# A change to a kernel

A Trainium2 kernel in raw Bass. Each change is traced through the code before it is run; then its result is given, and at the end why.

## The inputs

From the reference program:

~~~python
D_MODEL = 1024
BATCH = 1
SEQ = 256
DEPTH = 2
HGRN_HEADS = 8
HGRN_EXPAND = 128
HGRN_VDIM = 128
HGRN_KEY_WIDTH = HGRN_HEADS * HGRN_EXPAND
HGRN_VAL_WIDTH = HGRN_HEADS * HGRN_VDIM
HGRN_SCALE = HGRN_EXPAND ** -0.5
CHUNK = 64
F_MIN = 1e-6
CONV_CH = D_MODEL
CONV_K = 3
D_FF = 2816
N_EXPERTS = 8
TOP_K = 2
EPS = 1e-6
N_DENSE = (DEPTH + 1) // 2
N_MOE = DEPTH // 2
IN_SPLITS = (HGRN_KEY_WIDTH, HGRN_KEY_WIDTH, HGRN_VAL_WIDTH, HGRN_VAL_WIDTH,
             CONV_CH, CONV_CH, CONV_CH, D_MODEL, D_MODEL)
IN_WIDTH = sum(IN_SPLITS)
N_BRANCH = 4
BRANCH_W = 256
GM_GROUPS = 4
GM_CHUNK = 128
GM_GD = BRANCH_W // GM_GROUPS
POOL_WINDOWS = (2, 4, 8, 16)
POOL_GD = BRANCH_W // len(POOL_WINDOWS)
ATT_HEADS = 4
ATT_HD = BRANCH_W // ATT_HEADS
IDX_HEADS = 4
IDX_HD = 32
TOPK_MAX = 256
Q_BLOCK = 128
REL_BUCKETS = 32
REL_MAX_DIST = 128
CONV_K_2 = 31
IN_COLS = 2 * BRANCH_W + 4 * BRANCH_W + IDX_HEADS * IDX_HD + IDX_HD + IDX_HEADS + 2 * BRANCH_W + N_BRANCH * D_MODEL
def setup_inputs(seed=0):
    out = dict(first_inputs(seed))
    for name, value in second_inputs(seed + 1).items():
        if name != "x":
            out[name + "_2"] = value
    return out
def setup_inputs(seed=0):
    import zlib
    import numpy as np
    out = dict(_drawn_inputs(seed))
    spreads = {}
    factors = {'lower_bounds': 2.685, 'gm_v_g_2': 3.052, 'conv_ln_b_2': 4.691, 'conv_b_2': 3.182}
    for name, (base, spread) in spreads.items():
        noise = np.random.default_rng([zlib.crc32(name.encode()), seed]).standard_normal(out[name].shape)
        drawn = base * np.exp(spread * noise) if base else spread * noise
        out[name] = __import__('jax').numpy.asarray(drawn.astype(out[name].dtype))
    for name, factor in factors.items():
        out[name] = (out[name] * factor).astype(out[name].dtype)
    return out
~~~

## The kernel

This version passes the check below. Parts that the changes do not touch are left out, as marked.

~~~python
from contextlib import ExitStack, contextmanager
import numpy as np
import concourse.bass as bass
from concourse import mybir
F32 = mybir.dt.float32
F32R = mybir.dt.float32r
U8 = mybir.dt.uint8
I32 = mybir.dt.int32
ALU = mybir.AluOpType
ACT = mybir.ActivationFunctionType
AX = mybir.AxisListType.X
P = 128
S = 256
NT = S // P
D = 1024
KT = D // P
# ... lines 17 to 23 left out
CW = 512
# ... lines 25 to 30 left out
HALF = SLAB // 2
# ... lines 32 to 49 left out
class Tiles:
# ... lines 51 to 53 left out
        self.made, self.count, self.events, self.known = {}, {}, {}, known
# ... lines 55 to 59 left out
    def up(self, name, event=None, n=1):
        s = self.prefix + name
        self.count[s] = self.count.get(s, 0) + n
        if event:
            self.events[event] = (s, self.count[s])
        return self.sem(s), n
    def at(self, event):
        s, v = self.known.get(event, (None, 1)) if self.known is not None else ("first_pass", 1)
        assert s, event
        return self.sem(s), v
    def now(self, name):
        s = self.prefix + name
        return self.sem(s), self.count[s]
# ... lines 73 to 89 left out
    def memory(self):
# ... lines 91 to 93 left out
        self.XH = self.sb("XH", [P, KT, S], F32R)
        self.XL = self.sb("XL", [P, KT, S], F32R)
# ... lines 96 to 115 left out
        self.Z, self.GH, self.GL, self.SG, self.GN, self.GH_, self.GL_ = (z[n] for n in ("Z", "GH", "GL", "SG", "GN", "GH_", "GL_"))
        self.SG_, self.GN_, self.XEH, self.XEL, self.PM, self.PT, self.YH = (z[n] for n in ("SG_", "GN_", "XEH", "XEL", "PM", "PT", "YH"))
        self.LT, self.CVH, self.CVL = z["LT"], z["CVH"], z["CVL"]
        self.YL, self.GB, self.mo, self.Z2, self.HP, self.CA, self.CB, self.QT = (z[n] for n in ("YL", "GB", "mo", "Z2", "HP", "CA", "CB", "QT"))
        self.KTT, self.QI, self.LG, self.SCO, self.WRK, self.m8 = (z[n] for n in ("KTT", "QI", "LG", "SCO", "WRK", "m8"))
        self.X = self.sb("X", [P, NT, D])
        self.XN = self.sb("XN", [P, NT, D])
# ... lines 123 to 147 left out
        self.ident = self.sb("ident", [P, P])
# ... lines 149 to 152 left out
        self.ps = self.stack.enter_context(self.nc.psum_tensor("ps", [P, 8, CW], F32))
# ... lines 154 to 162 left out
    def seg(self, s):
        return self.Z[:, s * SEG:(s + 1) * SEG].rearrange("p (g t c) -> p g t c", g=2, t=NT)
    def conv_out(self):
        return self.Z[:, SCU * SEG:(SCU + 1) * SEG].rearrange("p (n c) -> p n c", c=S)
    def conv_in(self, n):
        at = (SQ if n % 2 == 0 else SF) * SEG
        return self.Z[:, at:at + 2 * CW].rearrange("p (i c) -> p i c", i=2)
    def head(self, s, h):
        at = s * SEG + (h // 4) * (NT * CW) + (h % 4) * P
        return self.Z[:, at:at + CW + P].rearrange("p (a c) -> p a c", c=P)[:, 0:5:4, :]
    def decays(self, b):
        return self.XN[:].rearrange("p t (l c) -> p t l c", l=8) if b == 0 else self.E1[:]
# ... lines 175 to 177 left out
    def skewed(self, h, t):
        at = S - P * t
        return self.skew[h, at:at + P * (2 * S - 1)].rearrange("(p l) -> p l", p=P)[:, 0:S]
class Engine:
    def __init__(self, eng, k):
# ... lines 183 to 188 stand in the diff
        return (self.n + self.shift) % RAW
    @contextmanager
    def again(self):
        kept = self.n
        self.n, self.shift, self.limit = 0, MOE_BASE, NE * FF_SLABS + LEAD
# ... lines 194 to 196 left out
def first_groups(l):
    return [(SF, 0), (SF, 1), (SQ, 0), (SQ, 1), (SV, 0), (SV, 1)]
def first_event(l, s, g):
    return f"m{l}.{'fvq'[s]}{g}"
UP, OVER = (2, 3, 6, 7), (4, 5, 6, 7)
# ... lines 202 to 207 stand in the diff
def probs(k):
    return k.XN[:].rearrange("p t d -> p (t d)").rearrange("p (s h q) -> p s h q", s=2, h=4)
def flat(v):
    return v.rearrange("p a b -> p (a b)")
class Sync(Engine):
    def slabs(self, upto, base=0):
        sp, k = self.eng, self.k
        while self.n < upto:
# ... lines 216 to 218 left out
            for h in range(2):
                part = slice(h * HALF, (h + 1) * HALF)
                sp.dma_start(k.raw[:, slot, part], k.a["W"][base + self.n, :, part]).then_inc(k.of(f"land{slot}{h}"), 16)
            self.n += 1
    def program(self):
        sp, k = self.eng, self.k
        for t in range(NT):
            for h in range(2):
                part = slice(h * CW, (h + 1) * CW)
                sp.dma_start(k.X[:, t, part], k.a["x"][t * P:(t + 1) * P, part]).then_inc(*k.up(f"d_x{t}{h}", f"x{t}{h}", 16))
# ... lines 229 to 239 left out
        for t in range(NT):
            sp.wait_ge(*k.at(f"g21p.out{t}1"))
            sp.dma_start(k.out[t * P:(t + 1) * P, :], k.X[:, t, :]).then_inc(*k.up("d_out", "stored", 16))
        sp.wait_ge(*k.at("stored"))
class Scalar(Engine):
    def hi(self, count=1):
        act, k = self.eng, self.k
        for _ in range(count):
            if self.n == self.limit:
                return
            slot, at = self.slot(), self.place_of()
            if self.n >= RING:
                act.wait_ge(k.of("pe_slab"), self.n - RING + 1)
            for h in range(2):
                part = slice(h * HALF, (h + 1) * HALF)
                act.wait_ge(k.of(f"land{at}{h}"), 16 * (self.n // RAW + 1))
                act.activation(k.whi[:, slot, part], k.raw[:, at, part], ACT.Copy).then_inc(*k.up("act_hi"))
            self.n += 1
    def turned(self, tag, gain, n=KT, at=0, bank0=0, into=None):
        act, k = self.eng, self.k
        for b in range(n // 2):
            bank, j = k.ps[:, bank0 + b, :], at + 2 * b
            act.wait_ge(*k.at(f"{tag}.tp{b}"))
            if gain is None:
                act.activation((into or k.XH)[:, j:j + 2, :], bank.rearrange("p (a b) -> p a b", a=2), ACT.Copy).then_inc(*k.up("act_split", f"{tag}{b}.h"))
                continue
            act.activation(k.XH[:, j, :], bank[:, 0:S], ACT.Copy, scale=gain(2 * b))
            act.activation(k.XH[:, j + 1, :], bank[:, S:], ACT.Copy, scale=gain(2 * b + 1)).then_inc(*k.up("act_split", f"{tag}{b}.h"))
    def split_tile(self, tag, t, gain):
        act, k = self.eng, self.k
# ... lines 270 to 277 stand in the diff
        self.eng.activation(k.rooted, k.eps, ACT.Sqrt)
    def norm_in(self, tag, gain):
        act, k = self.eng, self.k
        self.split_tile(tag, 0, gain)
        if self.finish:
            self.finish(1)
            self.finish = None
        self.hi()
        self.early = 0 if tag == "m0.n" else 1
        self.split_tile(tag, 1, gain)
        for t in range(NT):
            act.activation(k.XN[:, t, :], k.X[:, t, :], ACT.Square, accum_out=k.ss[:, t:t + 1]).then_inc(*k.up("act_step"))
        act.wait_ge(*k.now("act_step"))
        act.activation(k.rsin, k.ss, ACT.Sqrt, scale=1.0 / D, bias=k.eps).then_inc(*k.up("act_step", f"{tag}.rms"))
    def hi_pair(self):
        self.hi(2 - self.early)
        self.early = 0
    def first_group(self, l, n):
        act, k = self.eng, self.k
        T, (s, g) = f"m{l}.", first_groups(l)[n]
# ... lines 298 to 301 left out
        if s == SF:
# ... lines 303 to 306 left out
            if g == 0:
                act.wait_ge(*k.now("act_step"))
# ... lines 309 to 315 left out
    def late_group(self, T, it, j):
        act, k = self.eng, self.k
        n = 3 * it + j
        bank = 2 * (n % 2)
# ... lines 320 to 322 left out
        act.activation(to[:, 1], src[:, 1], ACT.Copy, scale=k.rsin[:, 1:2]).then_inc(*k.up("act_evac", f"{T}ev{j}.{it}"))
    def head_inputs(self, T, it):
        act, k = self.eng, self.k
        for b in range(2):
# ... lines 327 to 332 left out
            act.activation(k.LFH[:, b], k.head(SF, 2 * it + b), ACT.Copy).then_inc(*k.up("act_split", f"{T}lfh{b}.{it}"))
# ... lines 334 to 336 left out
            act.activation(stage[:, 0, 2:4, :], k.head(SQ, 2 * it + b), ACT.Copy, scale=HGRN_SCALE).then_inc(*k.up("act_split", f"{T}qs{b}.{it}"))
    def head_turned(self, T, it):
        act, k = self.eng, self.k
        for b in range(2):
            act.wait_ge(*k.at(f"{T}tq{b}.{it}"))
            act.activation(k.KQ[:, b], k.ps[:, 4 + b, :], ACT.Copy).then_inc(*k.up("act_evac", f"{T}kq{b}.{it}"))
# ... lines 343 to 349 left out
    def head_cross(self, T, it):
        act, k = self.eng, self.k
        for b in range(2):
# ... lines 353 to 355 left out
            act.activation(k.SC[:, b], k.ps[:, 4 + b, 0:P], ACT.Copy).then_inc(*k.up("act_split", f"{T}sx{b}.{it}"))
    def head_out(self, T, it):
        act, k = self.eng, self.k
        for b in range(2):
            h = 2 * it + b
            act.wait_ge(*k.at(f"{T}av{b}.{it}"))
            act.activation(k.head(SV, h), k.ps[:, 6 + b, 0:2 * P].rearrange("p (t c) -> p t c", t=NT), ACT.Copy).then_inc(*k.up("act_step"))
            for t in range(NT):
                col = 8 * (h // 4) + 4 * t + h % 4
                act.wait_ge(*k.now("act_step"))
                act.activation(k.SC[:, b], k.ps[:, 6 + b, t * P:(t + 1) * P], ACT.Square, accum_out=k.oss[:, col:col + 1]).then_inc(*k.up("act_step", f"{T}o{b}.{it}"))
    def conv_turned(self, T, n, bank):
# ... lines 368 to 371 left out
        act.activation(k.conv_in(n), k.ps[:, bank:bank + 2, :], ACT.Copy).then_inc(*k.up("act_evac", f"{T}c{n}.in"))
    def conv_split(self, T, g):
        act, k = self.eng, self.k
        act.wait_ge(*k.at(f"{T}c{2 * g + 1}.y"))
        act.activation(k.CVH[:, 4 * g:4 * g + 4, :], k.conv_out()[:, 4 * g:4 * g + 4, :], ACT.Copy).then_inc(*k.up("act_split", f"{T}cv{g}.h"))
    def mixer1(self, l):
        act, k = self.eng, self.k
        T = f"m{l}."
# ... lines 380 to 382 left out
        for n in range(6):
            self.hi_pair()
            self.first_group(l, n)
            if n == 0:
                act.wait_ge(*k.at(T + "lbs"))
                act.wait_ge(*k.at(T + "n.rms"))
                act.activation(flat(k.XN[:]), flat(k.ps[:, 4:8, :]), ACT.Copy).then_inc(*k.up("act_split", T + "lbd"))
# ... lines 390 to 436 left out
    def gate(self, T, g, tiles, norm):
# ... lines 438 to 453 left out
    def up(self, T, tiles, norm=None, after_first=None):
        for g in range(FF_GROUPS):
            self.hi_pair()
            if g:
                self.turn(T, g - 1, tiles)
            self.gate(T, g, tiles, norm)
            if g < NT and after_first:
                after_first(g)
    def down(self, T, tiles, between=None):
# ... lines 463 to 493 left out
    def distances(self, g):
# ... lines 495 to 498 left out
        act.activation(k.RB[:].rearrange("p t h l -> p (t h l)").rearrange("p (h l) -> p h l", h=4), k.ps[:, 4:8, :], ACT.Copy).then_inc(*k.up("act_step", "distc"))
    def experts(self, T):
# ... lines 501 to 503 left out
        for e in range(NE):
# ... lines 505 to 508 left out
            act.activation(k.YH[:], flat(k.ps[:, 4:6, :]), ACT.Copy, scale=k.gslot).then_inc(*k.up("act_split", f"{U}.yh"))
    def moe(self):
# ... lines 511 to 527 left out
        for t in range(NT):
            act.wait_ge(*k.at("x.end_dve" if t else "x.end_dve0"))
            act.activation(k.XN[:, t, :], k.X[:, t, :], ACT.Square, accum_out=k.ss[:, t:t + 1]).then_inc(*k.up("act_step"))
            act.wait_ge(*k.now("act_step"))
            act.activation(k.rs[:, t:t + 1], k.ss[:, t:t + 1], ACT.Sqrt, scale=1.0 / D, bias=k.eps).then_inc(*k.up("act_step", f"fin.rms{t}"))
    def post(self, T, t, ready, src, junk):
# ... lines 534 to 536 left out
        act.wait_ge(*k.at(f"{ready}{t}"))
        act.activation(junk, src(t), ACT.Square, accum_out=k.ss[:, t:t + 1]).then_inc(*k.up("act_step", f"{T}.ss{t}"))
        act.wait_ge(*k.now("act_step"))
        act.activation(k.rs[:, t:t + 1], k.ss[:, t:t + 1], ACT.Sqrt, scale=1.0 / D, bias=k.eps).then_inc(*k.up("act_step", f"{T}.rms{t}"))
# ... lines 541 to 547 left out
    def wide_group(self, T, n):
        act, k = self.eng, self.k
        g, src = ORDER2[n], k.ps[:, 2 * (n % 2):2 * (n % 2) + NT, :]
        Z = k.Z2[:].rearrange("p (n t c) -> p n t c", t=NT, c=CW)
# ... lines 552 to 570 left out
    def mixer2(self, l):
        act, k = self.eng, self.k
        T = f"x{l}m."
        ps, pc, sm, rs = k.ps, k.pc2, k.small, k.rsin
        HP, CA, CB, QT, KTT, QI = k.HP, k.CA, k.CB, k.QT, k.KTT, k.QI
        Z = k.Z2[:].rearrange("p (n t c) -> p n t c", t=NT, c=CW)
# ... lines 577 to 586 left out
        self.early = 0
# ... lines 588 to 600 left out
        act.activation(QI[:], ps[:, 4, :].rearrange("p (c t) -> p c t", c=2), ACT.Copy).then_inc(*k.up("act_evac", T + "qi"))
# ... lines 602 to 609 left out
        act.activation(HP[:, :, 30:], ps[:, 4, :].rearrange("p (c t) -> p c t", c=2), ACT.Copy).then_inc(*k.up("act_evac", T + "hp"))
# ... lines 611 to 614 left out
        act.activation(KTT[:], ps[:, 7, :].rearrange("p (c t) -> p c t", c=2), ACT.Copy).then_inc(*k.up("act_evac", T + "tc"))
# ... lines 616 to 619 left out
        for t in range(NT):
            act.activation(CB[:, 1, :], V[:, t, :], ACT.Square, accum_out=ss[:, t:t + 1]).then_inc(*k.up("act_step"))
            act.wait_ge(*k.now("act_step"))
# ... lines 623 to 632 left out
        act.activation(CB[:], ps[:, 5, :].rearrange("p (c t) -> p c t", c=2), ACT.Copy).then_inc(*k.up("act_evac", T + "gout"))
# ... lines 634 to 638 left out
        act.activation(DT, ps[0:64, 5, :].rearrange("p (a b) -> p a b", a=2), ACT.Copy).then_inc(*k.up("act_evac", T + "dt0"))
# ... lines 640 to 642 left out
        act.activation(DT, ps[0:64, 5, :].rearrange("p (a b) -> p a b", a=2), ACT.Copy).then_inc(*k.up("act_evac", T + "dt1"))
# ... lines 644 to 646 left out
        for c in range(2):
            act.activation(HP[:, c, 0:S], ps[:, 7, c * S:(c + 1) * S], ACT.Copy, scale=pc[:, 96 + c:97 + c]).then_inc(*k.up("act_evac", T + "plout"))
# ... lines 649 to 651 left out
        act.wait_ge(*k.at(T + "o"))
        act.activation(QT[:], ps[:, 6, :].rearrange("p (c t) -> p c t", c=2), ACT.Copy).then_inc(*k.up("act_evac", T + "aout"))
        for n, (done, src) in enumerate(((T + "conv", CA[:]), (T + "gout", CB[:]), (T + "plout", HP[:, :, 0:S]), (T + "aout", QT[:]))):
            act.wait_ge(*k.at(done))
            if n == 0:
# ... lines 657 to 664 stand in the diff
    def program(self):
        act, k = self.eng, self.k
        act.wait_ge(*k.at("ones1"))
        self.root_table()
        self.hi()
# ... lines 670 to 680 left out
class Vector(Engine):
    def lo(self, count=1):
        dve, k = self.eng, self.k
        for _ in range(count):
            if self.n == self.limit:
                return
            slot, at = self.slot(), self.place_of()
            for h in range(2):
                part = slice(h * HALF, (h + 1) * HALF)
                dve.wait_ge(k.of("act_hi"), 2 * self.n + h + 1)
                dve.tensor_tensor(k.wlo[:, at, part], k.raw[:, at, part], k.whi[:, slot, part], ALU.subtract).then_inc(*k.up("dve_lo"))
            self.n += 1
    def step(self, ins, event=None):
        ins.then_inc(*self.k.up("dve_step", event))
        self.eng.wait_ge(*self.k.now("dve_step"))
    def turned(self, tag, gain, n=KT, at=0, bank0=0, into=None):
        dve, k = self.eng, self.k
        XH, XL = into or (k.XH, k.XL)
        for b in range(n // 2):
            bank, j = k.ps[:, bank0 + b, :], at + 2 * b
            dve.wait_ge(*k.at(f"{tag}{b}.h"))
            if gain is None:
                dve.tensor_tensor(XL[:, j:j + 2, :], bank.rearrange("p (a b) -> p a b", a=2), XH[:, j:j + 2, :], ALU.subtract).then_inc(*k.up("dve_split", f"{tag}{b}.l"))
                continue
            dve.scalar_tensor_tensor(out=k.XL[:, j, :], in0=bank[:, 0:S], scalar=gain(2 * b), in1=k.XH[:, j, :], op0=ALU.mult, op1=ALU.subtract)
            dve.scalar_tensor_tensor(out=k.XL[:, j + 1, :], in0=bank[:, S:], scalar=gain(2 * b + 1), in1=k.XH[:, j + 1, :], op0=ALU.mult,
                                     op1=ALU.subtract).then_inc(*k.up("dve_split", f"{tag}{b}.l"))
    def rest_tile(self, tag, t, gain):
        dve, k = self.eng, self.k
# ... lines 710 to 718 stand in the diff
            self.finish(0)
        self.rest_tile(tag, 0, gain)
        added = tag in ("f0n", "m1.n", "e.n")
        if added:
            self.finish(1)
# ... lines 724 to 728 left out
        self.rest_tile(tag, 1, gain)
    def norm_in(self, tag, gain):
        dve, k = self.eng, self.k
        self.rest_tiles(tag, gain)
        dve.wait_ge(*k.at(f"{tag}.rms"))
        dve.reciprocal(k.rsin, k.rsin).then_inc(*k.up("dve_step", f"{tag}.rs"))
    def add(self, T, t, ready, src):
        dve, k = self.eng, self.k
        dve.wait_ge(*k.at(f"{ready}{t}"))
        for h in range(2):
            x = k.X[:, t, h * CW:(h + 1) * CW]
            dve.tensor_tensor(x, src(t)[:, h, :], x, ALU.add).then_inc(*k.up("dve_x", f"{T}{t}{h}"))
    def lower_bounds(self, T, l):
# ... lines 742 to 746 left out
        dve.tensor_tensor(e, a, both, ALU.subtract).then_inc(*k.up("dve_step", T + "lbe"))
        dve.wait_ge(*k.at(T + "lbx"))
        self.step(dve.tensor_tensor(s, e[:, 0], e[:, 1], ALU.add))
# ... lines 750 to 757 left out
        if l == 0:
            dve.wait_ge(*k.at("ident"))
        for n in range(2 * KT):
            d = dve.tensor_scalar(diag[:, n, :], k.ident[:], k.small[:, 104 + n:105 + n], None, ALU.mult)
        d.then_inc(*k.up("dve_step", T + "diag"))
    def forget(self, T, l, g):
# ... lines 764 to 772 left out
        dve.tensor_scalar(f, f, F_MIN, None, ALU.max).then_inc(*k.up("dve_step", T + "kn"))
    def head_rest(self, T, it):
        dve, k = self.eng, self.k
        for b in range(2):
            dve.wait_ge(*k.at(f"{T}lfh{b}.{it}"))
            dve.tensor_tensor(k.LFL[:, b], k.head(SF, 2 * it + b), k.LFH[:, b], ALU.subtract).then_inc(*k.up("dve_split", f"{T}lfl{b}.{it}"))
# ... lines 779 to 814 left out
    def conv3(self, T, l, n):
# ... lines 816 to 820 left out
        pair = [(2 * n + i, k.conv_in(n)[:, i, :]) for i in range(2)]
# ... lines 822 to 829 left out
    def conv_rest(self, T, g):
        dve, k = self.eng, self.k
        at = slice(4 * g, 4 * g + 4)
        dve.wait_ge(*k.at(f"{T}cv{g}.h"))
        dve.tensor_tensor(k.CVL[:, at, :], k.conv_out()[:, at, :], k.CVH[:, at, :], ALU.subtract).then_inc(*k.up("dve_split", f"{T}cv{2 * g + 1}.l"))
    def mixer1(self, l):
        dve, k = self.eng, self.k
        T = f"m{l}."
        c0, ps, pc = l * LCOLS, k.ps, k.pcols
# ... lines 839 to 844 left out
        if l == 0:
# ... lines 846 to 848 left out
            dve.tensor_copy(k.masks[:], k.mask_load[:]).then_inc(*k.up("dve_step", "masks"))
# ... lines 850 to 885 left out
        dve.tensor_tensor(YB[:, 0], ps[:, 0:2, :], k.seg(SGB)[:, 0], ALU.mult).then_inc(*k.up("dve_step", T + "b.ev0"))
# ... lines 887 to 891 left out
        dve.tensor_tensor(YB[:, 1], ps[:, 2:4, :], k.seg(SGB)[:, 1], ALU.mult).then_inc(*k.up("dve_step", T + "b.ev1"))
# ... lines 893 to 906 left out
    def gate(self, T, g, tiles, norm):
# ... lines 908 to 922 left out
    def up(self, T, tiles, norm=None, after_first=None):
        for g in range(FF_GROUPS):
            self.lo(2)
            if g:
                self.turn(T, g - 1, tiles)
            self.gate(T, g, tiles, norm)
            if g < NT and after_first:
                after_first(g)
    def down(self, T, tiles, between=None):
# ... lines 932 to 969 left out
    def experts(self, T, POS):
# ... lines 971 to 975 left out
        for e in range(NE):
# ... lines 977 to 980 left out
            dve.scalar_tensor_tensor(out=k.YL[:], in0=flat(k.ps[:, 4:6, :]), scalar=k.gslot, in1=k.YH[:], op0=ALU.mult, op1=ALU.subtract).then_inc(*k.up("dve_split", f"{U}.yl"))
# ... lines 982 to 985 left out
    def first_max(self, src, m, onehot):
        dve, k = self.eng, self.k
        A, TM, RI = k.hot(1), k.mo[:, 292:294], k.small[:, 144:152]
# ... lines 989 to 995 left out
    def router_tables(self):
# ... lines 997 to 999 left out
        dve.tensor_scalar(k.small[:, 144:152], k.iota[:, 0:NE], -1.0, float(NE), ALU.mult, ALU.add).then_inc(*k.up("dve_step"))
        dve.wait_ge(*k.at("e.rw"))
        self.step(dve.tensor_copy(k.RWS[:, :, 0:NE], k.RW[:]))
        dve.tensor_tensor(k.RWS[:, :, NE:], k.RW[:], k.RWS[:, :, 0:NE], ALU.subtract).then_inc(*k.up("dve_step", "e.rws"))
    def bias_rows(self):
# ... lines 1005 to 1008 left out
        dve.tensor_copy(rbb, rbt.rearrange("p (h o) -> p h o", o=1).broadcast_to([REL_BUCKETS, 4, P])).then_inc(*k.up("dve_step", "rbb"))
    def moe(self):
        dve, k = self.eng, self.k
        ps, mo, rs = k.ps, k.mo, k.rsin
# ... lines 1013 to 1022 left out
        dve.tensor_copy(k.LT[0:2 * NE, :], ps[0:2 * NE, 6, 0:S]).then_inc(*k.up("dve_step", "e.ltc"))
# ... lines 1024 to 1034 left out
        self.step(dve.scalar_tensor_tensor(out=B, in0=OH1, scalar=-BIG, in1=LG, op0=ALU.mult, op1=ALU.add))
# ... lines 1036 to 1041 left out
        x.then_inc(*k.up("dve_step", "e.xn"))
# ... lines 1043 to 1067 left out
        for t in range(NT):
# ... lines 1069 to 1072 left out
            for h in range(2):
                part = slice(h * CW, (h + 1) * CW)
                dve.scalar_tensor_tensor(out=k.X[:, t, part], in0=k.X[:, t, part], scalar=k.rs[:, t:t + 1], in1=k.GB[:, part], op0=ALU.mult,
                                         op1=ALU.mult).then_inc(*k.up("dve_x", f"fin.out{t}{h}"))
    def post(self, T, t, src, scale):
# ... lines 1078 to 1082 left out
        dve.tensor_tensor(k.XN[:, t, :], src(t), k.GP[:], ALU.mult).then_inc(*k.up("dve_step"))
# ... lines 1084 to 1087 left out
        for h in range(2):
            x = k.X[:, t, h * CW:(h + 1) * CW]
            dve.scalar_tensor_tensor(out=x, in0=k.XN[:, t, h * CW:(h + 1) * CW], scalar=rs, in1=x, op0=ALU.mult, op1=ALU.add).then_inc(*k.up("dve_x", f"{T}.out{t}{h}"))
# ... lines 1091 to 1096 left out
    def attend_logits(self, T, t, l):
# ... lines 1098 to 1104 left out
        for r in range(2):
            dve.scalar_tensor_tensor(out=LG[:, r:4:2, :], in0=k.ps[:, 6 + r, :].rearrange("p (b c) -> p b c", b=2), scalar=0.125, in1=k.RB[:, t, r:4:2, :], op0=ALU.mult,
                                     op1=ALU.add).then_inc(*k.up("dve_step", f"{T}lg{t}"))
        dve.wait_ge(*k.at(T + "n1"))
        dve.wait_ge(*k.now("dve_step"))
        self.step(dve.tensor_tensor(LG[:], LG[:], NM.rearrange("p (o c) -> p o c", o=1).broadcast_to([P, 4, S]), ALU.add))
        self.step(dve.tensor_reduce(mx, LG[:], AX, ALU.max))
        dve.tensor_tensor(LG[:], LG[:], over_heads(mx), ALU.subtract).then_inc(*k.up("dve_step", f"{T}lm{t}"))
    def attend_probs(self, T, t):
# ... lines 1114 to 1116 left out
        self.step(dve.tensor_reduce(sums, LG[:], AX, ALU.add))
        self.step(dve.reciprocal(sums, sums))
        dve.tensor_tensor(LG[:], LG[:], over_heads(sums), ALU.mult).then_inc(*k.up("dve_step", f"{T}p{t}"))
    def topk(self, T, r):
# ... lines 1121 to 1129 left out
        if r == TOPK // 8 - 1:
            dve.tensor_scalar(SCO[:], W[:], -3.2e38, -BIG, ALU.is_gt, ALU.mult).then_inc(*k.up("dve_step", T + "n0"))
    def conv(self, T, taps):
# ... lines 1133 to 1135 left out
        for j in taps:
            if j == 0:
                dve.wait_ge(*k.at(T + "hp"))
                for c in range(2):
                    x = dve.tensor_scalar(CA[:, c, :], HP[:, c, 0:S], dw(c, 0), pc[:, 86 + c:87 + c], ALU.mult, ALU.add)
            else:
# ... lines 1142 to 1147 stand in the diff
        ps, pc, sm = k.ps, k.pc2, k.small
        HP, CA, CB, SCO = k.HP, k.CA, k.CB, k.SCO
        Z = k.Z2[:].rearrange("p (n t c) -> p n t c", t=NT, c=CW)
        U, V, A, GT = Z[:, 0, :, 0:BW], Z[:, 0, :, BW:], Z[:, 3, :, 0:BW], Z[:, 3, :, BW:]
        WI = sm[:, 80:88].rearrange("p (t h) -> p t h", t=NT)
        REL = flat(k.XN[:]).rearrange("p (h t s) -> p h t s", h=4, t=NT)
# ... lines 1154 to 1164 left out
        for h in range(4):
            for t in range(NT):
                if h == 0:
                    x = dve.tensor_scalar(SCO[:, t, :], REL[:, h, t], WI[:, t, h:h + 1], None, ALU.mult)
                else:
                    x = dve.scalar_tensor_tensor(out=SCO[:, t, :], in0=REL[:, h, t], scalar=WI[:, t, h:h + 1], in1=SCO[:, t, :], op0=ALU.mult, op1=ALU.add)
            self.step(x, T + "s0" if h == 3 else None)
        self.lo()
        dve.memset(HP[:, :, 0:30], 0.0).then_inc(*k.up("dve_step"))
        dve.wait_ge(*k.now("dve_step"))
# ... lines 1175 to 1184 left out
        for c in range(2):
            x = dve.scalar_tensor_tensor(out=CA[:, c, :], in0=ps[:, 5, 0:S], scalar=-1.0 / BW, in1=CA[:, c, :], op0=ALU.mult, op1=ALU.add)
        self.step(x)
        dve.tensor_tensor(CB[:], CA[:], CA[:], ALU.mult).then_inc(*k.up("dve_step", T + "sq"))
# ... lines 1189 to 1191 left out
        for c in range(2):
            dve.tensor_tensor(CA[:, c, :], CA[:, c, :], CB[:, 0, :], ALU.mult).then_inc(*k.up("dve_step", T + "ln"))
# ... lines 1194 to 1204 left out
        for t in range(NT):
            x = dve.tensor_tensor(V[:, t, :].rearrange("p (g d) -> p g d", g=4), ps[:, 5, t * BW:(t + 1) * BW].rearrange("p (g d) -> p g d", g=4), wb, ALU.add)
# ... lines 1207 to 1212 left out
        self.lo()
        self.lo()
        self.attend_probs(T, 1)
        self.lo()
        self.lo()
# ... lines 1218 to 1238 stand in the diff
    def program(self):
        dve, k = self.eng, self.k
        dve.memset(k.eps, EPS).then_inc(*k.up("dve_step"))
        dve.memset(k.ones1[:], 1.0).then_inc(*k.up("dve_step", "ones1"))
        self.lo()
# ... lines 1244 to 1258 left out
class Tensor(Engine):
    def slab(self, terms, event=None):
        pe, k = self.eng, self.k
        slot, at = self.slot(), self.place_of()
        pe.wait_ge(k.of("dve_lo"), 2 * self.n + 2)
        for term in terms:
            mm = self.term(slot, at, *term)
        mm.then_inc(*k.up("pe_slab", event))
        self.n += 1
    def term(self, slot, at, ps, xh, xl, cols, first, last):
        pe, k = self.eng, self.k
# ... lines 1270 to 1276 stand in the diff
        slots.append(self.slot())
        ats.append(self.place_of())
        self.n += 1
        for t in range(NT):
            for s, terms in enumerate((first, second)):
                half = len(terms) // 2
                if between:
                    between(8 * t + 4 * s)
                if t == 0:
                    pe.wait_ge(k.of("dve_lo"), 2 * (self.n - 2 + s) + 2)
                for i, term in enumerate(terms[t * half:(t + 1) * half]):
                    if between and i:
                        between(8 * t + 4 * s + 4 * i / half)
# ... lines 1290 to 1296 stand in the diff
    def columns(self, half, bank, XH, XL, tiles=NT, step=1):
        return [(self.k.ps[:, bank + step * t, :], XH[:, 4 * half + c, t * P:(t + 1) * P], XL[:, 4 * half + c, t * P:(t + 1) * P],
                 slice(c * CW, (c + 1) * CW), half == 0 and c == 0, half == 1 and c == 3)
                for t in range(tiles) for c in range(4)]
    def rows(self, j, n, GH, GL, banks):
        return [(self.k.ps[:, banks[t][h], :], GH[:, 2 * j + c, t * P:(t + 1) * P], GL[:, 2 * j + c, t * P:(t + 1) * P],
                 slice(c * D + h * CW, c * D + (h + 1) * CW), j == 0 and c == 0, j == n - 1 and c == 1)
                for t in range(len(banks)) for c in range(2) for h in range(2)]
    def turned(self, tag, ready, src, n=KT, bank0=0, ready2=()):
        pe, k = self.eng, self.k
        for e in ready:
            pe.wait_ge(*k.at(e))
        for b in range(n // 2):
            if b == n // 4:
                for e in ready2:
                    pe.wait_ge(*k.at(e))
            bank = k.ps[:, bank0 + b, :]
            for i in range(2):
                for t in range(NT):
                    mm = pe.transpose(bank[:, i * S + t * P:i * S + (t + 1) * P], src(2 * b + i, t), k.ident[:])
            mm.then_inc(*k.up("pe_turn", f"{tag}.tp{b}"))
# ... lines 1318 to 1330 stand in the diff
    def leave(self, tag, first, second, events):
        self.pair(first, second, events, None, lambda s: self.norm_tile(tag, 0) if s == 14 and tag else None)
    def project(self, event, bank, step=1, split=None, XH=None, XL=None, between=None):
        pe, k = self.eng, self.k
        for half in range(2):
            if split:
                pe.wait_ge(*k.at(f"{split}{2 * half + 1}.l"))
            self.slab(self.columns(half, bank, XH or k.XH, XL or k.XL, step=step), event if half else None)
            if between and half == 0:
                between()
    def lower_bounds(self, T):
# ... lines 1342 to 1347 left out
        mm.then_inc(*k.up("pe_prod", T + "lbs"))
    def late_half(self, T, it, j, half):
# ... lines 1350 to 1358 left out
        self.slab(self.columns(half, 2 * (n % 2), k.XH, k.XL), f"{T}u{j}.mm.{it}" if half else None)
    def conv_turn(self, T, n, it, j):
        pe, k = self.eng, self.k
        g, bank = n // 2, 2 * ((3 * it + j) % 2)
# ... lines 1363 to 1384 left out
    def head_sums(self, T, it, b):
# ... lines 1386 to 1399 left out
        mm.then_inc(*k.up("pe_prod", f"{T}cum{b}.{it}"))
    def head_scores(self, T, it, b):
# ... lines 1402 to 1412 left out
        mm.then_inc(*k.up("pe_prod", f"{T}sc{b}.{it}"))
    def head_out(self, T, it):
        pe, k = self.eng, self.k
        pe.wait_ge(*k.at(f"{T}sm1.{it}"))
        for b in range(2):
            E = k.decays(b)
            pe.matmul(k.ps[:, 4 + b, 0:P], E[:, 0, 7, :], E[:, 1, 7, :], start=True, stop=True).then_inc(*k.up("pe_prod", f"{T}sc2{b}.{it}"))
# ... lines 1420 to 1423 left out
        for b in range(2):
            o, vv = k.ps[:, 6 + b, :], k.head(SV, 2 * it + b)
            pe.wait_ge(*k.at(f"{T}sx{b}.{it}"))
            pe.matmul(o[:, P:2 * P], k.SC[:, b], vv[:, 0, :], start=False, stop=True).then_inc(*k.up("pe_prod", f"{T}av{b}.{it}"))
    def mixer1(self, l):
        pe, k = self.eng, self.k
        T = f"m{l}."
        if l == 0:
            pe.wait_ge(*k.at("pcols"))
            pe.wait_ge(*k.at("ident"))
# ... lines 1434 to 1478 left out
    def turn(self, T, g, tiles):
        pe, k = self.eng, self.k
        r = g % 3
        GN, turned = (k.GN[:, r], k.ps[:, 6:8, 0:S]) if tiles == NT else (k.GN_[:, r:r + 1], k.ps[:, 3, 0:S].rearrange("p (a b) -> p a b", a=2))
# ... lines 1483 to 1489 left out
    def up(self, T, tiles, norm=None, after_first=None):
        pe, k = self.eng, self.k
        XH, XL = (k.XH, k.XL) if tiles == NT else (k.XEH, k.XEL)
        for g in range(FF_GROUPS):
            if g >= 3:
                pe.wait_ge(*k.at(f"{T}.gn{g - 3}"))
            if norm and g == 0:
                self.enter(norm, self.columns(0, 0, XH, XL), self.columns(1, 0, XH, XL), (None, f"{T}.mm0"))
            for half in range(2 if g or not norm else 0):
                self.slab(self.columns(half, tiles * (g % 3), XH, XL, tiles), f"{T}.mm{g}" if half else None)
            if g:
                self.turn(T, g - 1, tiles)
            if g < NT and after_first:
                after_first(g)
    def down(self, T, tiles, between=None, then=None):
        pe, k = self.eng, self.k
        GH, GL, banks = (k.GH, k.GL, ((0, 1), (4, 5))) if tiles == NT else (k.GH_, k.GL_, ((4, 5),))
# ... lines 1507 to 1582 left out
    def moe(self):
        pe, k = self.eng, self.k
        ps, mo = k.ps, k.mo
# ... lines 1586 to 1593 left out
        mm.then_inc(*k.up("pe_prod", "e.lt"))
# ... lines 1595 to 1606 left out
        pe.matmul(o[:, 2 * NE:3 * NE], k.ltri[:, 1, :], SEL[:, 1, :], start=False, stop=True).then_inc(*k.up("pe_prod", "e.cum"))
# ... lines 1608 to 1618 left out
        self.down(T, NT, then=then)
    def attend_logits(self, T, t):
# ... lines 1621 to 1625 left out
        mm.then_inc(*k.up("pe_prod", f"{T}qk{t}"))
# ... lines 1627 to 1636 left out
    def channel_sum(self, event, src):
# ... lines 1638 to 1640 left out
        mm.then_inc(*k.up("pe_prod", event))
    def pool_windows(self, T, half):
# ... lines 1643 to 1648 left out
        mm.then_inc(*k.up("pe_prod", f"{T}d{half}"))
    def pool_project(self, T, half):
# ... lines 1651 to 1653 left out
        mm.then_inc(*k.up("pe_prod", f"{T}pj{half}"))
    def mixer2(self, l):
        pe, k = self.eng, self.k
        T = f"x{l}m."
        ps = k.ps
        Z = k.Z2[:].rearrange("p (n t c) -> p n t c", t=NT, c=CW)
        U, V = Z[:, 0, :, 0:BW], Z[:, 0, :, BW:]
        Q, K, VA, A = Z[:, 1, :, BW:], Z[:, 2, :, 0:BW], Z[:, 2, :, BW:], Z[:, 3, :, 0:BW]
# ... lines 1662 to 1683 left out
        mm.then_inc(*k.up("pe_prod", T + "ip"))
# ... lines 1685 to 1716 left out
        mm.then_inc(*k.up("pe_prod", T + "mix"))
# ... lines 1718 to 1720 left out
        for c in range(2):
            for t in range(NT):
                mm = pe.transpose(ps[:, 5, c * S + t * P:c * S + (t + 1) * P], U[:, t, c * P:(c + 1) * P], k.ident[:])
# ... lines 1724 to 1741 left out
        self.attend_turn(T, 1)
        main()
        pe.wait_ge(*k.at(T + "pt1"))
        for h in range(4):
            o = ps[64 * (h % 2):64 * (h % 2) + 64, 6, (h // 2) * S:(h // 2 + 1) * S]
# ... lines 1747 to 1765 stand in the diff
        self.ffn1()
        self.mixer1(1)
        self.moe()
        self.eng.wait_ge(*self.k.at("rb"))
        self.norm_tile("g10n", 0)
# ... lines 1771 to 1776 left out
class Pool(Engine):
    def start(self):
        pool, k = self.eng, self.k
        pool.dma_start(k.pcols[:], k.a["pcols"]).then_inc(*k.up("d_pcols", "pcols", 16))
        pool.memset(k.ident[:], 0.0).then_inc(*k.up("pool_step", "ident0"))
        pool.wait_ge(*k.at("ident0"))
        pool.affine_select(out=k.ident[:], in_=k.ident[:], compare_op=ALU.not_equal, fill=1.0, base=0, pattern=[[-1, P]],
                           channel_multiplier=1).then_inc(*k.up("pool_step", "ident"))
# ... lines 1785 to 1788 left out
        pool.iota(k.iota_[:].bitcast(I32), pattern=[[1, P]], base=0, channel_multiplier=0).then_inc(*k.up("pool_step", "e.iota_"))
        pool.memset(k.ltri[:, 1:3, :], 1.0).then_inc(*k.up("pool_step", "e.ltri1"))
        pool.wait_ge(*k.at("e.ltri1"))
        pool.affine_select(out=k.ltri[:, 0, :], in_=k.ltri[:, 1, :], compare_op=ALU.is_gt, fill=0.0, base=0, pattern=[[1, P]],
                           channel_multiplier=-1).then_inc(*k.up("pool_step", "e.ltri"))
    def loads2(self):
# ... lines 1795 to 1799 left out
        pool.memset(k.ones[:], 1.0).then_inc(*k.up("pool_step", "ones"))
        pool.dma_start(k.pc2[:], k.a["pc2"][0]).then_inc(*k.up("d_pc2", "pc2", 16))
    def moe(self):
        pool, k = self.eng, self.k
        pool.wait_ge(*k.at("m1.out11"))
        pool.dma_start(k.GB[:], k.a["norm_ffn"][1:2, :].broadcast_to([P, D])).then_inc(*k.up("d_gb", "e.gb", 16))
# ... lines 1806 to 1814 left out
        pool.dma_start(k.GB[:], k.a["final_norm"].rearrange("(o d) -> o d", o=1).broadcast_to([P, D])).then_inc(*k.up("d_fin", "fin.g", 16))
    def post_gain(self, T, ready, name, l):
        pool, k = self.eng, self.k
        for e in ready:
            pool.wait_ge(*k.at(e))
        pool.dma_start(k.GP[:], k.a[name][l:l + 1, :].broadcast_to([P, D])).then_inc(*k.up("d_gp", T + "g", 16))
    def causal(self, event, done, base):
        pool, k = self.eng, self.k
        pool.wait_ge(*k.at(event))
        for t in range(NT):
            pool.affine_select(out=k.SCO[:, t, :], in_=k.SCO[:, t, :], compare_op=ALU.is_ge, fill=-BIG, base=t * P, pattern=[[-1, S]],
                               channel_multiplier=1).then_inc(*k.up("pool_step", done))
    def layer2(self, l):
        pool, k = self.eng, self.k
        T = f"x{l}m."
        pool.dma_start(k.WS[:], k.a["gm_wsT"][l]).then_inc(*k.up("d_ws", f"ws{l}", 16))
        pool.dma_start(k.PW[0:64], k.a["pool_w_2"][l].rearrange("g c d -> c g d")).then_inc(*k.up("d_pw", f"pw{l}", 16))
        pool.dma_start(k.gvb[:], k.a["gm_v_g_2"][l:l + 1, :].broadcast_to([P, BW])).then_inc(*k.up("d_gvb", f"gvb{l}", 16))
        pool.wait_ge(*k.at(f"ws{l}"))
        pool.affine_select(out=k.WS[:], in_=k.WS[:], compare_op=ALU.is_ge, fill=0.0, base=0, pattern=[[0, 4], [1, P]],
                           channel_multiplier=-1).then_inc(*k.up("pool_step", f"wsm{l}"))
        self.post_gain(f"g1{l}p", ["fin.out11", "rb"] if l == 0 else ["g20p.out11"], "ffn1_post_g_2", l)
# ... lines 1837 to 1842 stand in the diff
            pool.dma_start(k.pc2[:], k.a["pc2"][1]).then_inc(*k.up("d_pc2", "pc2n", 16))
            pool.wait_ge(*k.at("g20p.out11"))
    def program(self):
        self.start()
        self.loads2()
# ... lines 1848 to 1876 left out
def level_tables():
    s, t = np.arange(P)[:, None], np.arange(P)[None, :]
    mats, masks = [], []
    for m in LEVELS:
        same = s // (2 * m) == t // (2 * m)
        first = (t // m) % 2 == 0
# ... lines 1883 to 1965 left out
~~~

## The check

Each version is built for the chip and then run in the instruction-level simulator with its race detector on. The run must end, and the outputs must be finite and agree with the reference within bounds. A version can fail by a data race, a semaphore race, a deadlock, NaN or inf, wrong values, a read of memory that it has not written, or a refusal by the build. The simulator fills memory that was never written with NaN and refuses most reads of bytes that still belong to an earlier tile.

## Change 1, to the kernel above

~~~diff
--- before.py
+++ after.py
@@ -183,6 +183,10 @@
         self.eng, self.k = eng, k
         self.n, self.shift, self.limit = 0, 0, N_SLABS
         self.early, self.owed, self.finish = 0, 0, None
+    def branch_rows(self, k):
+        Z = k.Z2[:].rearrange("p (n t c) -> p n t c", t=NT, c=CW)
+        return [k.XN[:].rearrange("p t (h c) -> p t h c", h=2)] + [
+            Z[:, n:n + 2].rearrange("p n t c -> p (n t c)").rearrange("p (t h c) -> p t h c", t=NT, h=2) for n in (0, 2)]
     def slot(self):
         return (self.n + self.shift) % RING
     def place_of(self):
@@ -202,6 +206,7 @@
 ENTRY = {"m0.n": ("x", UP, UP, 4), "f0n": ("m0.out", OVER, OVER, 4), "m1.n": ("f0.out", UP, UP, 4), "e.n": ("m1.out", OVER, (4, 5, 0, 2), 0),
          "g10n": ("fin.out", (0, 1, 2, 3), UP, 8), "x0m.n": ("g10p.out", UP, (3, 6, 7, 4), 8), "g20n": ("x0m.p.out", (0, 1, 2, 3), (2, 3, 4, 5), 8),
          "g11n": ("g20p.out", UP, UP, 8), "x1m.n": ("g11p.out", UP, (3, 6, 7, 4), 8), "g21n": ("x1m.p.out", (0, 1, 2, 3), (2, 3, 4, 5), 8)}
+ENTRY.update({f"x{l}m.y": (f"x{l}m.Ym", (4, 5, 0, 1), (2, 3, 0, 1), 8) for l in range(2)})
 ORDER2 = [3, 0, 1, 2] + list(range(4, 12))
 def over_heads(v):
     return v.rearrange("p (h o) -> p h o", o=1).broadcast_to([P, 4, S])
@@ -270,8 +275,10 @@
         banks = ENTRY[tag][1 + t]
         for p in range(KT // 2):
             act.wait_ge(*k.at(f"{tag}.tp{t}{p}"))
-            for c in (2 * p, 2 * p + 1):
+            for c in (2 * p, 2 * p + 1) if gain else ():
                 x = act.activation(k.XH[:, c, t * P:(t + 1) * P], k.ps[:, banks[p], c % 2 * P:(c % 2 + 1) * P], ACT.Copy, scale=gain(c))
+            if gain is None:
+                x = act.activation(k.XH[:, 2 * p:2 * p + 2, t * P:(t + 1) * P], k.ps[:, banks[p], 0:2 * P].rearrange("p (a b) -> p a b", a=2), ACT.Copy)
             x.then_inc(*k.up("act_split", f"{tag}.h{t}{p}"))
     def root_table(self):
         k = self.k
@@ -657,8 +664,10 @@
                 act.wait_ge(*k.at(T + "w11.mm"))
             act.activation(k.XH[:, 2 * n:2 * n + 2, :], src, ACT.Copy).then_inc(*k.up("act_split", f"{T}xh{n}"))
         self.hi(4)
-        self.turned(T + "y", None)
-        self.hi(3)
+        self.split_tile(T + "y", 0, None)
+        self.hi()
+        self.split_tile(T + "y", 1, None)
+        self.hi(2)
         self.finish = lambda t: self.post(T + "p", t, T + "mm1.", lambda t: flat(ps[:, 4 + 2 * t:6 + 2 * t, :]), k.Z2[:, 0:D])
         self.finish(0)
         self.hi()
@@ -710,9 +719,13 @@
         banks = ENTRY[tag][1 + t]
         for p in range(KT // 2):
             dve.wait_ge(*k.at(f"{tag}.h{t}{p}"))
-            for c in (2 * p, 2 * p + 1):
+            for c in (2 * p, 2 * p + 1) if gain else ():
                 x = dve.scalar_tensor_tensor(out=k.XL[:, c, t * P:(t + 1) * P], in0=k.ps[:, banks[p], c % 2 * P:(c % 2 + 1) * P], scalar=gain(c),
                                              in1=k.XH[:, c, t * P:(t + 1) * P], op0=ALU.mult, op1=ALU.subtract)
+            if gain is None:
+                part = slice(t * P, (t + 1) * P)
+                x = dve.tensor_tensor(k.XL[:, 2 * p:2 * p + 2, part], k.ps[:, banks[p], 0:2 * P].rearrange("p (a b) -> p a b", a=2),
+                                      k.XH[:, 2 * p:2 * p + 2, part], ALU.subtract)
             x.then_inc(*k.up("dve_split", f"{tag}.l{t}{p}"))
     def rest_tiles(self, tag, gain):
         if self.finish:
@@ -1142,6 +1155,18 @@
                 for c in range(2):
                     x = dve.scalar_tensor_tensor(out=CA[:, c, :], in0=HP[:, c, j:j + S], scalar=dw(c, j), in1=CA[:, c, :], op0=ALU.mult, op1=ALU.add)
             self.step(x, T + "cv" if j == 30 else None)
+    def gated(self, T, n, t, ready, into, event):
+        dve, k = self.eng, self.k
+        bank, gate = 4 * (n % 2) + 2 * t, 4 + 2 * (3, 0, 1, 2)[n]
+        Z = k.Z2[:].rearrange("p (n t c) -> p n t c", t=NT, c=CW)
+        dve.wait_ge(*k.at(ready))
+        dve.tensor_tensor(into[:, t], k.ps[:, bank:bank + 2, :], Z[:, gate:gate + 2, t, :], ALU.mult).then_inc(*k.up("dve_step", event))
+    def merged(self, T, t, Y, TM):
+        dve, k = self.eng, self.k
+        dve.wait_ge(*k.at(f"{T}y3{t}"))
+        dve.wait_ge(*k.at(f"{T}Y2{t}"))
+        for h in range(2):
+            dve.tensor_tensor(Y[:, t, h], Y[:, t, h], TM[:, t, h], ALU.add).then_inc(*k.up("dve_step", f"{T}Ym{t}{h}"))
     def mixer2(self, l):
         dve, k = self.eng, self.k
         T = f"x{l}m."
@@ -1218,21 +1243,26 @@
         for n, src in enumerate((CA[:], CB[:], HP[:, :, 0:S], k.QT[:])):
             dve.wait_ge(*k.at(f"{T}xh{n}"))
             dve.tensor_tensor(k.XL[:, 2 * n:2 * n + 2, :], src, k.XH[:, 2 * n:2 * n + 2, :], ALU.subtract).then_inc(*k.up("dve_split", f"{T}xl{n}"))
-        Y = k.XN[:].rearrange("p t (h c) -> p t h c", h=2)
-        TM = Z[:, 0:2].rearrange("p n t c -> p (n t c)").rearrange("p (t h c) -> p t h c", t=NT, h=2)
+        Y, TM, TN = self.branch_rows(k)
         dve.wait_ge(*k.at(T + "z11"))
-        for n, branch in enumerate((3, 0, 1, 2)):
-            banks = (0, 2) if n % 2 == 0 else (4, 6)
-            self.lo()
-            dve.wait_ge(*k.at(f"{T}br{n}"))
-            for t in range(NT):
-                x = dve.tensor_tensor(Y[:, t] if n == 0 else TM[:, t], ps[:, banks[t]:banks[t] + 2, :], Z[:, 4 + 2 * branch:6 + 2 * branch, t, :], ALU.mult)
-            self.step(x, f"{T}y{n}")
-            if n:
-                for h in range(2):
-                    x = dve.tensor_tensor(Y[:, :, h], Y[:, :, h], TM[:, :, h], ALU.add).then_inc(*k.up("dve_step", f"{T}Y{h}" if n == 3 else None))
-                dve.wait_ge(*k.now("dve_step"))
-        self.turned(T + "y", None)
+        self.lo()
+        self.gated(T, 0, 0, f"{T}br0", Y, None)
+        self.gated(T, 0, 1, f"{T}br0", Y, f"{T}y0")
+        self.lo()
+        self.gated(T, 1, 0, f"{T}br1", TM, f"{T}y10")
+        self.gated(T, 1, 1, f"{T}br1", TM, f"{T}y1")
+        self.lo()
+        self.gated(T, 2, 0, f"{T}br20", TN, f"{T}y20")
+        dve.wait_ge(*k.at(f"{T}Y10"))
+        self.gated(T, 3, 0, f"{T}br30", TM, f"{T}y30")
+        self.merged(T, 0, Y, TM)
+        self.gated(T, 2, 1, f"{T}br21", TN, f"{T}y21")
+        self.rest_tile(T + "y", 0, None)
+        self.lo()
+        dve.wait_ge(*k.at(f"{T}Y11"))
+        self.gated(T, 3, 1, f"{T}br31", TM, f"{T}y31")
+        self.merged(T, 1, Y, TM)
+        self.rest_tile(T + "y", 1, None)
         self.lo(3)
         self.owed = 1
         self.finish = lambda t: self.post(T + "p", t, lambda t: flat(ps[:, 4 + 2 * t:6 + 2 * t, :]), 1.0)
@@ -1270,7 +1300,7 @@
         pe.matmul(ps, xh, k.whi[:, slot, cols], start=first, stop=False)
         pe.matmul(ps, xh, k.wlo[:, at, cols], start=False, stop=False)
         return pe.matmul(ps, xl, k.whi[:, slot, cols], start=False, stop=last)
-    def pair(self, first, second, events, split=None, between=None):
+    def pair(self, first, second, events, split=None, between=None, early=None):
         pe, k = self.eng, self.k
         slots, ats = [self.slot()], [self.place_of()]
         self.n += 1
@@ -1290,7 +1320,9 @@
                     if split and i % 2 == 0:
                         pe.wait_ge(*k.at(f"{split}.l{t}{i // 2 if half == KT else 2 * s + i // 2}"))
                     mm = self.term(slots[s], ats[s], *term)
-                if t == 0 and s == 1 and events[0]:
+                if t == 0 and s == 0 and early:
+                    mm.then_inc(*k.up("pe_prod", early))
+                elif t == 0 and s == 1 and events[0]:
                     mm.then_inc(*k.up("pe_prod", events[0]))
                 elif t == 1:
                     mm.then_inc(*k.up("pe_slab", events[1 + s]))
@@ -1318,13 +1350,14 @@
     def norm_tile(self, tag, t):
         pe, k = self.eng, self.k
         ready, banks = ENTRY[tag][0], ENTRY[tag][1 + t]
+        X = k.XN if tag.endswith("y") else k.X
         for p in range(KT // 2):
             if p % 2 == 0:
                 pe.wait_ge(*k.at(f"{ready}{t}{p // 2}"))
             if t and p == 0:
                 pe.wait_ge(*k.at(f"{tag}.l03"))
             for c in (2 * p, 2 * p + 1):
-                mm = pe.transpose(k.ps[:, banks[p], c % 2 * P:(c % 2 + 1) * P], k.X[:, t, c * P:(c + 1) * P], k.ident[:])
+                mm = pe.transpose(k.ps[:, banks[p], c % 2 * P:(c % 2 + 1) * P], X[:, t, c * P:(c + 1) * P], k.ident[:])
             mm.then_inc(*k.up("pe_turn", f"{tag}.tp{t}{p}"))
     def enter(self, tag, first, second, events):
         self.pair(first, second, (None,) + events, tag, lambda s: self.norm_tile(tag, 1) if s == ENTRY[tag][3] else None)
@@ -1747,19 +1780,27 @@
             pe.matmul(o, VA[:, 0, h * 64:(h + 1) * 64], probs(k)[:, 0, h, :], start=True, stop=False, skip_group_check=True)
             mm = pe.matmul(o[:, P:], VA[:, 1, h * 64:(h + 1) * 64], probs(k)[:, 1, h, P:], start=False, stop=True, skip_group_check=True)
         mm.then_inc(*k.up("pe_prod", T + "o"))
-        for n in range(4):
+        def branch(n):
             banks = ((0, 1), (2, 3)) if n % 2 == 0 else ((4, 5), (6, 7))
-            pe.wait_ge(*k.at(f"{T}xl{n}"))
-            if n == 0:
-                pe.wait_ge(*k.at(T + "z11"))
-            if n == 1:
-                pe.wait_ge(*k.at(T + "aout"))
-            if n >= 2:
-                pe.wait_ge(*k.at(f"{T}y{n - 2}"))
-            self.slab([(ps[:, banks[t][h], :], k.XH[:, 2 * n + c, t * P:(t + 1) * P], k.XL[:, 2 * n + c, t * P:(t + 1) * P],
-                        slice(c * D + h * CW, c * D + (h + 1) * CW), c == 0, c == 1) for t in range(NT) for c in range(2) for h in range(2)], f"{T}br{n}")
-        self.turned(T + "y", [T + "Y0"], lambda i, t: k.XN[:, t, i * P:(i + 1) * P], ready2=[T + "Y1"])
-        self.project(f"{T}mm0", 4, step=2, split=T + "y")
+            return [(ps[:, banks[t][h], :], k.XH[:, 2 * n + c, t * P:(t + 1) * P], k.XL[:, 2 * n + c, t * P:(t + 1) * P],
+                     slice(c * D + h * CW, c * D + (h + 1) * CW), c == 0, c == 1) for t in range(NT) for c in range(2) for h in range(2)]
+        def inside(s):
+            if s == 0:
+                pe.wait_ge(*k.at(T + "xl2"))
+                pe.wait_ge(*k.at(T + "y0"))
+            elif s == 4:
+                pe.wait_ge(*k.at(T + "xl3"))
+                pe.wait_ge(*k.at(T + "y1"))
+            elif s == 14:
+                self.norm_tile(T + "y", 0)
+        pe.wait_ge(*k.at(T + "xl0"))
+        pe.wait_ge(*k.at(T + "z11"))
+        self.slab(branch(0), T + "br0")
+        pe.wait_ge(*k.at(T + "xl1"))
+        pe.wait_ge(*k.at(T + "aout"))
+        self.slab(branch(1), T + "br1")
+        self.pair(branch(2), branch(3), (T + "br30", T + "br21", T + "br31"), between=inside, early=T + "br20")
+        self.enter(T + "y", self.columns(0, 4, k.XH, k.XL, step=2), self.columns(1, 4, k.XH, k.XL, step=2), (None, T + "mm0"))
         self.leave(f"g2{l}n", self.columns(0, 5, k.XH, k.XL, step=2), self.columns(1, 5, k.XH, k.XL, step=2), (T + "mm1.0", None, T + "mm1.1"))
     def program(self):
         self.mixer1(0)
@@ -1837,6 +1878,13 @@
         self.post_gain(T + "p", [f"g1{l}p.out11"], "mix_post_g_2", l)
         self.causal(T + "s0", T + "s1", 0)
         self.causal(T + "n0", T + "n1", 0)
+        Y, TM, TN = self.branch_rows(k)
+        for n, rows in ((1, TM), (2, TN)):
+            for t in range(NT):
+                pool.wait_ge(*k.at(f"{T}y{n}{t}" if n == 2 or t == 0 else f"{T}y1"))
+                if n == 2:
+                    pool.wait_ge(*k.at(f"{T}Y1{t}"))
+                pool.tensor_tensor(Y[:, t], Y[:, t], rows[:, t], ALU.add).then_inc(*k.up("pool_step", f"{T}Y{n}{t}"))
         self.post_gain(f"g2{l}p", [T + "p.out11"], "ffn2_post_g_2", l)
         if l == 0:
             pool.wait_ge(*k.at("g20n.l13"))
~~~

### Trace

**Step 1. The diff, hunk by hunk.**
- `Engine.branch_rows`: views Y = XN, TM = Z2 groups 0-1, TN = Z2 groups 2-3, each [P, t, h, 512].
- `ENTRY`: adds `x{l}m.y`, ready `x{l}m.Ym`, banks (4,5,0,1) and (2,3,0,1), second tile at 8.
- Scalar `split_tile`, Vector `rest_tile`: a `gain is None` form, two XH/XL chunks at a time.
- Scalar `mixer2`: `turned` plus `hi(3)` becomes split 0, `hi()`, split 1, `hi(2)`.
- Vector `gated`, `merged` and the `mixer2` tail: products per tile into Y, TM, TN; events y0, y10, y1, y20, y21, y30, y31, Ym.
- Tensor `pair`: `early` event. `norm_tile`: source XN for tags ending in "y".
- Tensor `mixer2`: branches 2 and 3 become a pair, then `enter`.
- Pool `layer2`: four adds, events Y10, Y11, Y20, Y21.

**Step 2. Event names.** `norm_tile` waits `f"{ready}{t}{p // 2}"`, that is Ym00, Ym01, Ym10, Ym11; `merged` produces `Ym{t}{h}`. Pool waits y10, y1, y20, y21, all produced by `gated`. DVE waits br0, br1, br20, br30, br21, br31; PE gives br0 and br1 by `slab`, br20 by `early`, and the last three from `events`. Removed names (br2, br3, y2, y3, Y0, Y1) have no printed reader left. Lines left out could hold one; that is not guessed at.

**Step 3. The pair by hand.** `branch(n)` has 8 terms ordered t, c, h, so half = 4 and `terms[t*4:(t+1)*4]` is one token tile. `between` gets 0..3 (t0, branch 2), 4..7 (t0, branch 3), 8..11 (t1, branch 2), 12..15. `inside(14)` is hit once, at i=2, since 8+4+4*2/4 = 14.0. br20 is attached at t=0, s=0; br30 at t=0, s=1 through the `elif`; br21 and br31 at t=1. Other callers pass no `early` and keep their branches.

**Step 4. PSUM banks.** `bank = 4*(n%2)+2*t` gives 0, 2 for even n and 4, 6 for odd, which matches `banks`. Could branch 2 overwrite banks 0-3 before they are read? s=0 waits y0, the later of two in-order DVE products. s=4 waits y1 before banks 4-7. Tile 0's transposes go to 4, 5, 0, 1: Ym00 follows y30 (banks 4, 5 read) and Y20, which follows y20 (banks 0, 1 read). The open branch 3 group is in banks 6, 7, so a cleared bank touches no unfinished sum.

`enter` writes bank 4 at t=0 after `y.l00`; bank 4 held only p=0, read by ScalarE and then VectorE before l00. Tile 1's transposes at s=8 wait l03 (banks 0, 1 read) and Ym1x (banks 2, 3 read through y21 and Y21). Bank 6 at t=1 waits l10, itself behind y31. `leave` uses 5 and 7, both read by then. No two engines meet in a bank; the Trainium skill's page on PSUM makes that a bank rule, and the order above satisfies it.

**Step 5. XH and XL reuse.** Does split tile 0 destroy operands of branch 3 still to run? After transpose tile 0 the remaining terms are c=1, t=1, reading XH[:, 7, 128:256]. The split writes columns 0:128 only. The t=0 terms precede the transposes, and the skill's page on TensorE states that matmuls complete in program order. Tile 1 is transposed after the whole pair. Closed.

**Step 6. SBUF rows.** TN[:,0] is Z group 2 (K, VA), TN[:,1] is group 3 (A, GT). VA is read by the attention matmuls ending at `T + "o"`, ahead of br20 on PE. A and GT feed the conv output, which precedes xl0, waited before br0. The gate groups are 4-11, disjoint from 0-3.

Y[:,0] is written by gated(0,0), added to by Pool after y10 (a later count on `dve_step`), again after y20 and Y10, then by DVE after Y20. TM[:,0] is rewritten by gated(3,0) only after Y10, and TM[:,1] after Y11. `merged` waits its own y3t, so the VectorE read-after-write is covered. Pool waits Y1t before its second add. Pool operands are all SBUF, so its lack of PSUM access is respected. The later `post` junk, Z2[:,0:D], equals TM[:,0], finished before mm1.0.

**Step 7. Wait cycles without slabs.** PE at s=14 needs Ym00. DVE reaches it through br20, Y10, br30, Y20; Pool runs Y10, Y11, Y20 from y10, y1, y20. None needs PE past 14. DVE then waits br21 (at s=11, already issued), next rest tile 0, which needs ScalarE and tp0. br31 needs only PE's last two terms. PE in `enter` needs l00-l03, then Ym1, then l1x. No cycle here.

**Step 8. Slab counts, VectorE.** Let L be the slabs split ahead of the PE when the tail begins. br30 needs the fourth slab after three `lo` calls: L+3 ≥ 4. `enter` needs the sixth at t=0, s=1, before the s=8 transposes, with only four `lo` calls before rest tile 1: L+4 ≥ 6, so L ≥ 2. Is that assured?

The old tail gave 7 `lo`, and `self.owed = 1` marks one more. The following `enter("g20n")` also transposes tile 1 at 8, so it needs 10 slabs before rest tile 1. The extra `lo` there lies in left-out lines of `rest_tiles`. ScalarE's visible sequence is 8 in the tail, 1 in `norm_in`, 1 in `hi_pair`; VectorE's `up` does `lo(2)`. Balanced totals leave exactly one `lo` hidden, so L+8 ≥ 10 in the passing code. L ≥ 2 follows from that balance, though the hidden lines are unseen.

**Step 9. Slab counts, ScalarE.** Let A be its lead. The new `hi()` between the splits makes relative slab A+4 and waits `pe_slab` for A+5-RING consumed; only four branch slabs are available before split 1, so A ≤ RING-1. In passing code the `hi()` between `g20n`'s splits makes slab A+8 and needs A+9-RING ≤ 8, the same bound. The first four `hi` need at most four consumed, and br3's finish needs no ScalarE. Totals stay 7 and 7.

**Step 10. Operands.** `gain` callables are truthy, so old tags keep the old loop. The None form is [P,2,128] on all operands: one PSUM input and one SBUF input on VectorE, legal. XN is float32 transposed by `k.ident`, as X is. No tag except the new one ends in "y".

**Step 11. Weighing.** No fault is found in banks, rows, names or shapes. The riskiest new access is the write of tile 0's split into XH while branch 3 is unfinished; the column slice `t * P:(t + 1) * P` with the order at 14 closes it. The residual risk is a hang if the lead at the tail were one slab, which the `g20n` entry argues against. The forecast is a pass.

Verdict before the run: it passes the check (chance of passing: 82 in 100).

### Result

The version passed the check. It also gave the right result on a Trainium2 chip.

## Why change 1 passed

A near version failed with a data race:

~~~text
RaceCondition: Single-core race (core 0)
READ(XN) without proper synchronization with prior op WRITE(XN) which is Pool instruction #44, but this READ is only synchronized with Pool instructions through #43.
Prior Instruction I-2702 :  PL TensorTensor wait:S[dve_step]>=321 out=[dt.float32@XN_set:[[2048, 128], [1, 1024]]] in=[dt.float32@XN_set:[[2048, 128], [1, 1024]], dt.float32@Z2_set:[[12288, 128], [1, 1024]]] op=AluOpType.add  update:S[pool_step]++1
[cut]
~~~

From that version to this one:

~~~diff
--- before.py
+++ after.py
@@ -1883,4 +1883,6 @@
             for t in range(NT):
                 pool.wait_ge(*k.at(f"{T}y{n}{t}" if n == 2 or t == 0 else f"{T}y1"))
+                if n == 2:
+                    pool.wait_ge(*k.at(f"{T}Y1{t}"))
                 pool.tensor_tensor(Y[:, t], Y[:, t], rows[:, t], ALU.add).then_inc(*k.up("pool_step", f"{T}Y{n}{t}"))
         self.post_gain(f"g2{l}p", [T + "p.out11"], "ffn2_post_g_2", l)
~~~

Most exposed is the pair of Pool adds into one tile of `Y`, which is `XN`. The second add reads what the first wrote, with possibly only the other tile's add between them. `pool.wait_ge(*k.at(f"{T}Y1{t}"))` orders them: first add of tile t, `Y1{t}`, second add.

The near version differs only by lacking that wait. Its message names a Pool `TensorTensor` add, instruction I-2702, Pool #44, writing 1024 elements per partition of `XN`, and a READ ordered only through #43. The reader is cut off. Likely it is tile 0's second add: `y20` follows no VectorE wait on `Y10`. Tile 1's second add waits `y21`, issued after `merged` has waited `Y20`, a later `pool_step` count than `Y11`.

With that reader, the rule that the race detector applied is that Pool program order is not synchronization. The Trainium skill's GPSIMD page says consecutive Pool instructions are no barrier between cores and reports stale reads across different cores. Both adds start at partition 0, so by its map each core rereads its own partitions; on that page's text harm on a chip does not follow, and no chip run of the near version is shown.

Elsewhere `Ym` events order the transposes, and `t * P:(t + 1) * P` keeps the split off branch 3's remaining columns.

The trace in hindsight. The forecast was right. Step 6 decided it: it put the second add "after y20 and Y10", exactly the wait missing from the near version, and had VectorE rewrite `TM[:,0]` only after `Y10`. Step 11 ranked the XH slice as riskiest instead, while the run that failed points at the Pool adds. Step 8 rested on an unseen `lo` and step 9 on a lead bounded from existing order; the pass settles that no hang occurred. Step 6's claim about the readers of A and GT also rested on left-out lines, and the race detector found no conflict there.

To carry over. When accumulation moves to Pool as successive in-place adds, check that each add is ordered after the previous add on the same rows: by a wait on that add's event, by a wait on an event whose engine had already waited for it or for a later Pool add (as `y21` here), or by an explicit drain; the event of its other operand does not show this by itself.
